# A change to a kernel

A Trainium2 kernel in Tile. Each change is traced through the code before it is run; then its result is given, and at the end why.

## The inputs

From the reference program:

~~~python
D_MODEL = 1024
BATCH = 1
SEQ = 4096
DEPTH = 1
ATTN_HEADS = 8
ATTN_KV_HEADS = 2
ATTN_HEAD_DIM = 64
Q_PER_KV = ATTN_HEADS // ATTN_KV_HEADS
WINDOW = 128
ATTN_BLOCK = WINDOW
ATTN_WIDTH = ATTN_HEADS * ATTN_HEAD_DIM
KV_WIDTH = ATTN_KV_HEADS * ATTN_HEAD_DIM
HGRN_HEADS = 4
HGRN_KEY_DIM = 128
HGRN_VAL_DIM = 128
HGRN_WIDTH = HGRN_HEADS * HGRN_VAL_DIM
HGRN_KEY_WIDTH = HGRN_HEADS * HGRN_KEY_DIM
HGRN_CHUNK = 32
MIX_WIDTH = ATTN_WIDTH + HGRN_WIDTH
IN_SPLITS = [ATTN_WIDTH, KV_WIDTH, KV_WIDTH, HGRN_KEY_WIDTH, HGRN_KEY_WIDTH, HGRN_WIDTH, HGRN_WIDTH]
IN_WIDTH = sum(IN_SPLITS)
N_GROUPS = 4
EXPERTS_PER_GROUP = 8
N_EXPERTS = N_GROUPS * EXPERTS_PER_GROUP
TOP_K = 2
EXPERT_FF = D_MODEL // 4
NORM_EPS = 1e-6
NEG_INF = -1e30
kernel_name = "hymba_swa_sink_hgrn2_hmoe_layer"
_drawn_inputs = setup_inputs
def setup_inputs(seed: int = 0) -> dict:
    key = jax.random.key(seed)
    ks = jax.random.split(key, 24)
    f32 = jnp.float32
    L, D = DEPTH, D_MODEL
    def nrm(k, shape, scale):
        return jax.random.normal(k, shape, f32) * scale
    return {
        "x": nrm(ks[0], (BATCH, SEQ, D), 1.0),
        "c": nrm(ks[1], (BATCH, D), 1.0),
        "ln1_pre": 1.0 + nrm(ks[2], (L, D), 0.02),
        "ln1_post": 1.0 + nrm(ks[3], (L, D), 0.02),
        "ln2_pre": 1.0 + nrm(ks[4], (L, D), 0.02),
        "ln2_post": 1.0 + nrm(ks[5], (L, D), 0.02),
        "w_ada": nrm(ks[6], (L, D, 6 * D), 0.25 * D ** -0.5),
        "b_ada": nrm(ks[7], (L, 6 * D), 0.01),
        "w_in": nrm(ks[8], (L, D, IN_WIDTH), D ** -0.5),
        "attn_sinks": nrm(ks[9], (L, ATTN_HEADS), 0.5),
        "attn_out_norm": 1.0 + nrm(ks[10], (L, ATTN_WIDTH), 0.02),
        "hgrn_lb": nrm(ks[11], (L + 1, HGRN_KEY_WIDTH), 0.1),
        "hgrn_out_norm": 1.0 + nrm(ks[12], (L, HGRN_WIDTH), 0.02),
        "w_out": nrm(ks[13], (L, MIX_WIDTH, D), MIX_WIDTH ** -0.5),
        "w_router_group": nrm(ks[14], (L, D, N_GROUPS), D ** -0.5),
        "b_router_group": nrm(ks[15], (L, N_GROUPS), 0.01),
        "w_router_expert": nrm(ks[16], (L, D, N_EXPERTS), D ** -0.5),
        "b_router_expert": nrm(ks[17], (L, N_EXPERTS), 0.01),
        "w_exp_gate": nrm(ks[18], (L, N_EXPERTS, D, EXPERT_FF), D ** -0.5),
        "w_exp_up": nrm(ks[19], (L, N_EXPERTS, D, EXPERT_FF), D ** -0.5),
        "w_exp_down": nrm(ks[20], (L, N_EXPERTS, EXPERT_FF, D), EXPERT_FF ** -0.5),
    }
def setup_inputs(seed=0):
    import zlib
    import numpy as np
    out = dict(_drawn_inputs(seed))
    spreads = {}
    factors = {'ln1_pre': 4.386,
     'ln1_post': 5.681,
     'ln2_post': 29.891,
     'attn_sinks': 26.608,
     'attn_out_norm': 5.927,
     'hgrn_lb': 8.0,
     'hgrn_out_norm': 7.603,
     'b_router_group': 8.0,
     'b_router_expert': 5.51}
    for name, (base, spread) in spreads.items():
        noise = np.random.default_rng([zlib.crc32(name.encode()), seed]).standard_normal(out[name].shape)
        drawn = base * np.exp(spread * noise) if base else spread * noise
        out[name] = __import__('jax').numpy.asarray(drawn.astype(out[name].dtype))
    for name, factor in factors.items():
        out[name] = (out[name] * factor).astype(out[name].dtype)
    return out
~~~

## The kernel

This version passes the check below. Parts that the changes do not touch are left out, as marked.

~~~python
import math
from contextlib import ExitStack
import concourse.bass as bass
import concourse.tile as tile
from concourse import mybir
from concourse.masks import make_identity
from concourse._compat import with_exitstack
F32 = mybir.dt.float32
F16 = mybir.dt.float16
FR = mybir.dt.float32r
BF = mybir.dt.bfloat16
I32 = mybir.dt.int32
# ... lines 13 to 19 left out
P = 128
D = 1024
# ... lines 22 to 57 left out
        bufs = t.bufs or t.tag_meta.bufs
# ... lines 59 to 104 left out
        psum = any(s[6].space == PSUM for s in rd + wr)
# ... lines 106 to 175 left out
    def __init__(self, clock, pool, shape, dt, name, bufs, more=()):
# ... lines 177 to 180 left out
        self.bufs = len(self.slots)
# ... lines 182 to 207 left out
    def tile(self, shape, dt):
        n = 1
        for d in shape[1:]:
            n *= d
        words = -(-n * SIZE.get(dt, 4) // 4)
        self.used += words
        t = self.flat[:shape[0], self.used - words:self.used].bitcast(dt)
        dims = "abcd"[:len(shape) - 1]
        return t.rearrange("p (%s) -> p %s" % (" ".join(dims), " ".join(dims)), **dict(zip(dims[1:], shape[2:])))
class Layer:
# ... lines 218 to 232 left out
    def copy(self, dst, src, scale=None):
        at, n = self.clock.at, src.free_size()
        if at.get("Activation", 0.0) + n / 1.2 + 50 <= at.get("DVE", 0.0) + n / 0.96 + 66:
            return self.nc.scalar.activation(dst, src, AF.Copy, scale=1.0 if scale is None else scale)
# ... lines 237 to 253 left out
    def rstd(self, pool, ss, n, width, name, bufs=None, also=None):
# ... lines 255 to 263 left out
    def setup(self, ctx):
# ... lines 265 to 273 left out
        self.list_d = d.tile([4 * T, 1], I32, name="list_d")
# ... lines 275 to 277 left out
        cst = self.cst = ctx.enter_context(tc.tile_pool(name="cst", bufs=1))
        self.ident = cst.tile([P, P], F32, name="ident")
        make_identity(nc, self.ident)
        self.mhalf = cst.tile([P, 4], F32, name="mhalf")
        nc.vector.memset(self.mhalf, -0.5)
        self.cum = cst.tile([P, 36], BF, name="cum")
        self.eord = cst.tile([P, 32], I32, name="eord")
        self.place = cst.tile([P, 2, 32], F32, name="place")
        self.pm = cst.tile([32, 32], F32, name="pm")
        self.cap = cst.tile([P, 32], BF, name="cap")
        self.trows = cst.tile([P, 1], I32, name="trows")
        self.spacer = cst.tile([1, 1], F32, name="spacer")
    def pools(self, ctx):
# ... lines 291 to 294 left out
        cst = ctx.enter_context(tc.tile_pool(name="b_c", bufs=1))
        self.gn, self.qsc, self.slope, self.distm = (cst.tile([P, n], F32, name=m) for m, n in (
            ("gn", KC), ("qsc", 4), ("slope", 8), ("distm", 2 * P)))
        self.st2 = {}
    def split16(self, dst_hi, dst_lo, src, scale):
        self.nc.scalar.activation(dst_hi, src, AF.Copy, scale=scale)
        self.nc.vector.scalar_tensor_tensor(dst_lo, src, scale, dst_hi, op0=ALU.mult, op1=ALU.subtract)
    def pow2floor(self, t):
        ti = t.bitcast(I32)
        self.nc.vector.tensor_scalar(ti, ti, 0x7F800000, None, op0=ALU.bitwise_and)
    def start(self, ip, w16h, load_x, h_sum, h_norm, h_flip, h_split, consts):
        nc, a, it, sw, isw, bA, bB, bnd = self.nc, self.a, self.it, self.sw, self.isw, self.bA, self.bB, self.bnd
        ps_j, ps_t, ps_s, ps_o = self.ps
        H, NW = 256, 4
# ... lines 309 to 343 left out
        def high(k, c, eng):
            v = slice(1024 * c, 1024 * c + 1024)
            if eng == "Activation":
                nc.scalar.activation(w16h[:, k, 0, v], wss[k][:, v], AF.Copy, scale=sw[:, k:k + 1])
            else:
                nc.vector.tensor_scalar_mul(w16h[:, k, 0, v], wss[k][:, v], sw[:, k:k + 1])
        def low(k, c):
            v = slice(1024 * c, 1024 * c + 1024)
            nc.vector.scalar_tensor_tensor(w16h[:, k, 1, v], wss[k][:, v], sw[:, k:k + 1], w16h[:, k, 0, v],
                                           op0=ALU.mult, op1=ALU.subtract)
        def ada(c):
            if c % 2 == 0:
                rows.append((ps_s, ps_j)[c // 4].tile([1, 2, H], F32, name=("ps_s", "ps_j")[c // 4]))
            for k in range(KC):
                nc.tensor.matmul(rows[-1][:, c % 2], self.cs[:, k:k + 1], was[c][:, k],
                                 start=(k == 0), stop=(k == KC - 1))
        def flip(i):
            row = ip.tile([1, 2, H], F32, name="row", bufs=2)
            nc.scalar.activation(row[:, 0], rows[i][:, 0], AF.Copy)
# ... lines 363 to 372 left out
        nc.vector.tensor_mul(self.cs, th, cc)
# ... lines 374 to 428 left out
    def feat(self, pool, w, hT, c0):
        pj = pool.tile([P, 2 * P], F32, name="ps_j")
        for k in range(KC):
            for i, (u, v) in enumerate(((0, 0), (0, 1), (1, 0))):
                self.nc.tensor.matmul(pj, w[:, k, u, c0:c0 + P], hT[:, k, v],
# ... lines 434 to 437 left out
    def tok(self, pool, w, hT, t, c0, n):
        pj = pool.tile([P, n], F32, name="ps_j")
        for k in range(KC):
            for i, (u, v) in enumerate(((0, 0), (0, 1), (1, 0))):
                self.nc.tensor.matmul(pj, hT[:, k, v, t * P:(t + 1) * P], w[:, k, u, c0:c0 + n],
# ... lines 443 to 445 left out
    def g_side(self, mp, pool, w16a):
# ... lines 447 to 450 left out
        H = 256
# ... lines 452 to 467 left out
            w = loaded[n]
            yield [w]
            nc.scalar.activation(w, w, AF.Abs, accum_out=am[:, n:n + 1])
            yield 2000.0
        nc.vector.tensor_reduce(sca, am.rearrange("p (k i) -> p k i", i=3), axis=AX.X, op=ALU.add)
        yield
        nc.vector.tensor_mul(sca, sca, self.sw)
        yield
        am = am[:, 0:4]
        nc.vector.tensor_reduce(am[:, 0:1], sca, axis=AX.X, op=ALU.max)
        yield
        nc.gpsimd.partition_all_reduce(am[:, 1:2], am[:, 0:1], P, bass.bass_isa.ReduceOp.max)
        yield
        self.pow2floor(am[:, 1:2])
        nc.vector.tensor_scalar(am[:, 1:2], am[:, 1:2], 2.0 ** -60, 2.0 ** -14, op0=ALU.max, op1=ALU.mult)
        yield
        nc.vector.tensor_mul(self.ita, am[:, 1:2], self.itv)
        self.st2["ita"] = True
        nc.vector.reciprocal(am[:, 2:3], am[:, 1:2])
        yield
        nc.vector.tensor_scalar_mul(sca, self.sw, am[:, 2:3])
        yield
        for k in range(KC):
            for i in range(3):
                load()
                w = loaded[3 * KC + 3 * k + i]
                yield [w]
                sc = sca[:, k:k + 1]
                if i == 2:
                    self.split16(w16a[:, k, 0, 512:], w16a[:, k, 1, 512:], w, sc)
                else:
                    hi, lo = (w16a[:, k, u, 0:512].rearrange("p (j s d) -> p s j d", s=2, d=64)[:, i]
                              for u in range(2))
                    self.split16(hi, lo, w.rearrange("p (j d) -> p j d", d=64), sc)
                yield 2000.0
        self.st2["w16a"] = True
        for n, (i, m, gain, c) in enumerate(mods):
            c0 = m * D + c * H
            acc = mp.tile([P, H], F32, name="m_acc", bufs=1)
            for k in range(KC):
                load()
                w = loaded[6 * KC + n * KC + k]
                yield [w]
                if k == 0:
                    nc.vector.tensor_scalar_mul(acc, w, self.cs[:, 0:1])
                else:
                    nc.vector.scalar_tensor_tensor(acc, w, self.cs[:, k:k + 1], acc, op0=ALU.mult, op1=ALU.add)
                yield 2000.0
            row = mp.tile([1, 2, H], F32, name="m_row", bufs=1)
            nc.scalar.dma_start(row[:, 0], a["b_ada"][:, c0:c0 + H])
            if gain:
                nc.scalar.dma_start(row[:, 1], a[gain][:, c * H:(c + 1) * H])
            yield
            pm = pool.tile([1, H], F32, name="ps_t")
            nc.tensor.matmul(pm, ones, acc, start=True, stop=True)
            r = mp.tile([1, H], F32, name="m_r", bufs=2)
            nc.vector.tensor_add(r, pm, row[:, 0])
            if m == 4:
                nc.vector.scalar_tensor_tensor(r, r, 1.0, row[:, 1], op0=ALU.add, op1=ALU.mult)
            elif gain:
                nc.vector.tensor_mul(r, r, row[:, 1])
            yield
            nc.sync.dma_start(self.mod_d[i][:, c * H:(c + 1) * H], r)
            yield 2000.0
    def sweep1(self, w16a):
        tc, nc, a, T = self.tc, self.nc, self.a, self.T
        NB = 2 * P
        NBLK = T // NB
        with ExitStack() as ctx:
            ent = ctx.enter_context
            cst = ent(tc.tile_pool(name="m_cst", bufs=1))
            sd = ent(tc.tile_pool(name="m_s", bufs=2))
            sm = ent(tc.tile_pool(name="m_sm", bufs=4))
            hp, fq, ik, xp, wp = self.sb
            ps_j, ps_t, ps_s, ps_o = self.ps
            w16 = wp.tile([P, KC, 2, 2048], F16, name="w")
            bA, bB, self.sw, self.isw, self.cs = (cst.tile([P, KC], F32, name=n) for n in ("bA", "bB", "sw", "isw", "cs"))
            self.bA, self.bB = bA, bB
            it = self.it = self.cst.tile([P, 5], F32, name="it")
            itv, ith = self.itv, self.ith = it[:, 0:1], it[:, 2:3]
# ... lines 548 to 554 stand in the diff
            def g_const():
                lbt = cst.tile([P, 2, 4], F32, name="lbt")
                for r in range(2):
# ... lines 558 to 567 stand in the diff
                lw = cst.tile([P, 4, 4], F32, name="lw")
                nc.vector.tensor_max(lw[:, 0], lbt[:, 0], lbt[:, 1])
                nc.vector.tensor_sub(lw[:, 1], lbt[:, 0], lw[:, 0])
                nc.vector.tensor_sub(lw[:, 2], lbt[:, 1], lw[:, 0])
                yield
                nc.scalar.activation(lw[:, 1:3], lw[:, 1:3], AF.Exp)
                yield
                nc.vector.tensor_add(lw[:, 3], lw[:, 1], lw[:, 2])
                yield
                nc.vector.reciprocal(lw[:, 3], lw[:, 3])
                nc.vector.tensor_mul(lw[:, 0], lw[:, 1], lw[:, 3])
                yield
                nc.vector.tensor_scalar(f1, lw[:, 0], -0.5, 0.5, op0=ALU.mult, op1=ALU.add)
                nc.vector.tensor_add(f0, lw[:, 0], f1)
            st = {}
            xf = a["x"][0]
            def load_x(b):
                for t in range(2):
                    x = xp.tile([P, D], F32, name="x", bufs=3)
                    nc.sync.dma_start(x, xf[(2 * b + t) * P:(2 * b + t + 1) * P, :])
                    st["x", 2 * b + t] = x
            def h_sum(b):
                ss = st["ss", b] = sm.tile([P, 2], F32, name="ssx")
                if b:
                    hT = st["h", b] = hp.tile([P, KC, 2, NB], F16, name="hT", bufs=2)
                for t in range(2):
                    junk = (hT[:, 2 * t:2 * t + 2].rearrange("p k u n -> p (k u n)") if b else
                            fq.tile([P, 4 * NB], F32, name="fs", bufs=2))
                    nc.scalar.activation(junk, st["x", 2 * b + t], AF.Square, accum_out=ss[:, t:t + 1])
            def h_norm(b, r, t):
                x = st["x", 2 * b + t]
                nc.vector.tensor_scalar_mul(x, x, r[:, t:t + 1])
            def h_flip(b, kk):
                pt = st["pt", b, kk] = ps_t.tile([P, 2, NB], F32, name="ps_t")
                for k2 in range(2):
                    for t in range(2):
                        k = 2 * kk + k2
                        nc.tensor.transpose(pt[:, k2, t * P:(t + 1) * P],
                                            st["x", 2 * b + t][:, k * P:(k + 1) * P], self.ident)
            def h_split(b, kk):
                hT = st["h", b]
                hf = sd.tile([P, 2, NB], F32, name="hf", bufs=2)
                for k2 in range(2):
                    k = 2 * kk + k2
                    nc.vector.tensor_scalar(hf[:, k2], st["pt", b, kk][:, k2], bA[:, k:k + 1], bB[:, k:k + 1],
                                            op0=ALU.mult, op1=ALU.add)
                yield [hf]
                nc.scalar.activation(hT[:, 2 * kk:2 * kk + 2, 0], hf, AF.Copy)
                yield
                nc.gpsimd.tensor_tensor(hT[:, 2 * kk:2 * kk + 2, 1], hf, hT[:, 2 * kk:2 * kk + 2, 0],
                                        op=ALU.subtract)
            def g_h(b, delay):
                yield delay
                yield [st["x", 2 * b], st["x", 2 * b + 1]]
                h_sum(b)
                yield
                r = self.rstd(sm, st["ss", b], 2, D, "rx")
                yield
                for t in range(2):
                    h_norm(b, r, t)
                    yield
                for kk in range(KC // 2):
                    yield ["ps_t", st["x", 2 * b], st["x", 2 * b + 1]]
                    h_flip(b, kk)
                    yield from h_split(b, kk)
                    yield
                yield from h_done(b)
            def h_done(b):
                hT = st["hT", b] = st["h", b]
                yield [hT]
                nc.sync.dma_start(self.hT_d[b], hT)
            def first_norm():
                r = self.rstd(sm, st["ss", 0], 2, D, "rx")
                for t in range(2):
                    h_norm(0, r, t)
            def first_split(kk):
                if not kk:
                    st["h", 0] = hp.tile([P, KC, 2, NB], F16, name="hT", bufs=2)
                for _ in h_split(0, kk):
                    pass
                if kk + 2 < KC // 2:
                    h_flip(0, kk + 2)
            def g_in(b):
                while ("hT", b) not in st:
                    yield WAIT
                hT = st["hT", b]
                yield [hT]
                while b >= 2 and ("o", 2 * b - 3) not in st:
                    yield WAIT
                fs = fq.tile([P, 4, NB], F32, name="fs", bufs=2)
                for h in range(4):
                    yield from self.feat(ps_j, w16, hT, 512 + h * P)
                    th = pp.tile([P, NB], F32, name="th")
                    nc.scalar.activation(th, self.pj, AF.Tanh, scale=ith)
                    nc.vector.tensor_scalar(fs[:, h], th, f1[:, h:h + 1], f0[:, h:h + 1],
                                            op0=ALU.mult, op1=ALU.add)
                st["f", b] = fs
                qs = hg.tile([P, 4, NB], F32, name="qs", bufs=2)
                for h in range(4):
                    yield from self.feat(ps_j, w16, hT, h * P)
                    th = pp.tile([P, NB], F32, name="th")
                    nc.scalar.activation(th, self.pj, AF.Tanh, scale=ith)
                    qh = pp.tile([P, NB], F32, name="qh")
                    nc.vector.tensor_scalar_mul(qh, self.pj, ith)
                    nc.vector.scalar_tensor_tensor(qs[:, h], th, 1.0, qh, op0=ALU.add, op1=ALU.mult)
                st["q", b] = qs
                for t in range(2):
                    n = 2 * b + t
                    yield from self.tok(ps_j, w16, hT, t, 1024, 512)
                    while n >= 3 and ("o", n - 3) not in st:
                        yield WAIT
                    iv = ik.tile([P, 512], F32, name="iv", bufs=3)
                    nc.scalar.activation(iv, self.pj, AF.Copy, scale=itv)
                    st["i", n] = iv
                    yield from self.tok(ps_j, w16, hT, t, 1536, 512)
                    th = pp.tile([P, 512], F32, name="thg")
                    nc.scalar.activation(th, self.pj, AF.Tanh, scale=ith)
                    gv = pp.tile([P, 512], F32, name="gv", bufs=3)
                    nc.vector.tensor_scalar_mul(gv, self.pj, ith)
# ... lines 687 to 693 stand in the diff
                fs = st["f", b]
                lf = t4()
                yield [fs]
                self.load_act_set(5)
                nc.scalar.activation(lf, fs, AF.Ln)
                self.load_act_set(0)
                yield [lf]
                lff = lf.rearrange("p (c h) n -> p c (h n)", c=2)
                rf = reset.rearrange("p c n -> p (c n)")
                for c in range(2):
                    nc.vector.tensor_tensor_scan(lff[:, c], rf, lff[:, c], 0.0, ALU.mult, ALU.add)
                    yield
                bs = lf.rearrange("p h (s n) -> p (h s) n", n=64)
                dt = t4()
                de = dt.rearrange("p h (s n) -> p (h s) n", n=64)
                nc.vector.tensor_tensor(de, bs, bs[:, :, 31:32].to_broadcast([P, 16, 64]), op=ALU.subtract)
                yield
                ed = t4()
                nc.scalar.activation(ed, dt, AF.Exp)
                nc.scalar.activation(dt, dt, AF.Exp, scale=-1.0)
                be = bs.rearrange("p (x s) n -> p x s n", s=2)
                ar = sm.tile([P, 8, 6], F32, name="ar", bufs=2)
                r0, r1 = be[:, :, 0, 31], be[:, :, 1, 31]
                e0, e1 = be[:, :, 0, 63], be[:, :, 1, 63]
                nc.vector.tensor_copy(ar[:, :, 0], r0)
                nc.vector.tensor_add(ar[:, :, 1], r1, e0)
                nc.vector.tensor_sub(ar[:, :, 3], e1, r1)
                nc.vector.tensor_sub(ar[:, :, 2], e0, r0)
                nc.vector.tensor_add(ar[:, :, 4], ar[:, :, 2], r1)
                nc.vector.tensor_add(ar[:, :, 2], ar[:, :, 2], e1)
                nc.vector.tensor_add(ar[:, :, 5], e0, e1)
                nc.vector.tensor_scalar(fs, fs, -1.0, 1.0, op0=ALU.mult, op1=ALU.add)
                yield [ar]
                nc.scalar.activation(ar, ar, AF.Exp)
# ... lines 728 to 754 stand in the diff
                    while ("i", n) not in st:
                        yield WAIT
                    v = st["i", n]
# ... lines 758 to 778 stand in the diff
                        nc.tensor.transpose(pk[:, h], ke[:, 2 * h + t].rearrange("p s n -> p (s n)"), self.ident)
                    keT = hg.tile([P, 4, P], F32, name="keT", bufs=2)
                    self.copy(keT, pk)
                    yield [keT, v]
                    S = st["S"]
                    pS = ps_s.tile([P, 4, P], F32, name="ps_s")
                    for h in range(4):
                        nc.tensor.matmul(pS[:, h], keT[:, h], v[:, h * P:(h + 1) * P], start=True, stop=True)
                    Sn = hg.tile([P, 4, P], F32, name="S", bufs=2)
                    for h in range(4):
                        nc.vector.scalar_tensor_tensor(Sn[:, h], S[:, h], ar[:, 2 * h + t, 5:6], pS[:, h],
                                                       op0=ALU.mult, op1=ALU.add)
                    st["S"] = Sn
                    yield [aT, S]
                    po = ps_o.tile([P, 4, P], F32, name="ps_o")
                    for h in range(4):
                        nc.tensor.matmul(po[:, h], aT[:, h], v[:, h * P:(h + 1) * P], start=True, stop=False)
                        nc.tensor.matmul(po[:, h], qb[:, 2 * h + t], S[:, h], start=False, stop=True)
                    while ("g", n) not in st:
                        yield WAIT
                    gv = st["g", n]
                    o2 = hg.tile([P, 4, P], F32, name="oh", bufs=2)
                    nc.scalar.activation(o2, po, AF.Square)
                    yield [o2, gv]
                    ss = sm.tile([P, 4], F32, name="ssh")
                    nc.vector.tensor_reduce(ss, o2, axis=AX.X, op=ALU.add)
                    o = hg.tile([P, 4, P], F32, name="oh", bufs=2)
                    nc.vector.tensor_tensor(o, po, gv.rearrange("p (h d) -> p h d", h=4), op=ALU.mult)
                    yield [ss]
                    r = self.rstd(sm, ss, 4, P, "rh")
                    yield
                    nc.vector.tensor_tensor(o, o, r.rearrange("p (h o) -> p h o", o=1).to_broadcast([P, 4, P]),
                                            op=ALU.mult)
                    yield
                    nc.sync.dma_start(self.hg_d[n], o.rearrange("p h d -> p (h d)"))
                    st["o", n] = True
            wv = Weave(self.clock)
            with tc.tile_pool(name="i_p", bufs=1) as ip:
                self.start(ip, w16, load_x, lambda: h_sum(0), first_norm,
                           lambda: [h_flip(0, kk) for kk in range(2)], first_split, g_const)
            wv.add(h_done(0))
            pp = ent(tc.tile_pool(name="m_p", bufs=2))
            hg = ent(tc.tile_pool(name="m_hg", bufs=1))
            S0 = hg.tile([P, 4, P], F32, name="S", bufs=2)
            nc.vector.memset(S0, 0.0)
            st["S"] = S0
            load_x(1)
            gside = self.g_side(sd, ps_t, w16a)
            def slice_side(k):
                for _, v in zip(range(k), gside):
                    yield v
            for b in range(NBLK):
                if b + 1 < NBLK:
                    wv.add(g_h(b + 1, 8000.0))
                else:
                    self.load_h(0)
                    wv.add(self.g_dist(sd))
                wv.add(slice_side(-(-424 // NBLK)))
                wv.add(g_hgrn(b))
                wv.run(g_in(b))
                if b + 2 < NBLK:
                    load_x(b + 2)
            def side():
                yield from gside
                st["side"] = True
            def until():
                while ("o", 2 * NBLK - 1) not in st or "side" not in st:
                    yield next(self.q0, WAIT)
            self.wv, self.q0 = wv, self.g_qkv(0, w16a)
            wv.add(side())
            wv.add(self.g_wo())
            wv.run(until())
    c16 = 2.0 ** -19
    def load_h(self, b):
        hT = self.sb[0].tile([P, KC, 2, 2 * P], F16, name="hT", bufs=2)
        self.nc.sync.dma_start(hT, self.hT_d[b])
        self.st2["hT", b] = hT
    def g_qkv(self, b, w16a):
        st, c16, (_, fq, ik, *_), ps_j = self.st2, self.c16, self.sb, self.ps[0]
        hT = st["hT", b]
# ... lines 859 to 877 left out
        qT = fq.tile([P, 4, 2 * P], F32, name="fs", bufs=2)
# ... lines 879 to 885 left out
    def g_dist(self, pool):
# ... lines 887 to 895 left out
        nc.gpsimd.iota(dist, pattern=[[-1, 2 * P]], base=P, channel_multiplier=1,
# ... lines 897 to 907 left out
        nc.vector.tensor_scalar(far, dist, float(P), big[:, 0:1], op0=ALU.is_ge, op1=ALU.mult)
# ... lines 909 to 913 left out
    def g_wo(self):
# ... lines 915 to 924 left out
        for k in range(KC):
            ws = staged[k]
            yield [ws, gn]
            nc.scalar.activation(wo[:, k, 0], ws, AF.Copy, scale=gn[:, k:k + 1])
# ... lines 929 to 933 left out
    def sweep2(self, w16a):
        tc, nc, a, T, NT = self.tc, self.nc, self.a, self.T, self.NT
        NB = 2 * P
        NBLK = T // NB
# ... lines 938 to 940 left out
        with ExitStack() as ctx:
            ent = ctx.enter_context
            cst = ent(tc.tile_pool(name="n_cst", bufs=1, reuse_waits="tile"))
            at = ent(tc.tile_pool(name="n_at", bufs=1, reuse_waits="tile"))
            op = ent(tc.tile_pool(name="n_o", bufs=2, reuse_waits="tile"))
            sm = ent(tc.tile_pool(name="n_sm", bufs=2, reuse_waits="tile"))
# ... lines 947 to 950 left out
            def const(shape, dt, name):
                return cst.tile(shape, dt, name=name)
            sinkb, br = const([P, 8], F32, "sinkb"), const([P, 36], F32, "br")
            G1, A2, B2 = (const([P, D], F32, f"mod{i}") for i in range(3))
            down, idi = const([P, 8], F32, "down"), const([P, NT], I32, "idi")
# ... lines 956 to 964 left out
            for i, t in ((1, A2), (2, B2), (0, G1)):
                nc.sync.dma_start(t, self.mod_d[i].to_broadcast([P, D]))
            nc.sync.dma_start(br[:, 0:4], self.bcast(a["b_router_group"], 4))
            nc.sync.dma_start(br[:, 4:36], self.bcast(a["b_router_expert"], 32))
            def g_const():
                jp = op.tile([P, P], I32, name="xr")
                nc.gpsimd.iota(jp, pattern=[[1, P]], base=0, channel_multiplier=-1)
# ... lines 972 to 975 left out
                nc.gpsimd.iota(down, pattern=[[-1, 8]], base=8, channel_multiplier=0,
                               allow_small_or_imprecise_dtypes=True)
                nc.gpsimd.iota(idi, pattern=[[P, NT]], base=0, channel_multiplier=1)
# ... lines 979 to 998 left out
                nc.scalar.activation(wr16[:, :, 0], wr, AF.Copy, scale=rs[:, 6:7])
# ... lines 1000 to 1010 left out
                filli = op.tile([P, T // 32], I32, name="xr")
# ... lines 1012 to 1016 left out
            def g_attn(n):
# ... lines 1018 to 1029 left out
                for jj in range(2):
                    ps = [ps_s.tile([P, 2, 2 * P], F32, name="ps_s") for _ in range(2)]
                    for j2 in range(2):
                        for g in range(2):
                            r = slice(64 * g, 64 * g + 64)
# ... lines 1035 to 1074 left out
                def tr(g, kb):
# ... lines 1076 to 1082 left out
                    nc.scalar.activation(pT[g, kb][:, 0], pt, AF.Copy)
                    nc.vector.tensor_tensor(pT[g, kb][:, 1], pt, pT[g, kb][:, 0], op=ALU.subtract)
                mixa = mix[:, 0:512].rearrange("p (h d) -> p h d", d=64)
                def pv(g):
# ... lines 1087 to 1093 left out
                    nc.scalar.activation(o, po[:, :, 1], AF.Copy)
                    yield [mix]
                    nc.vector.tensor_tensor(o, po[:, :, 0], o, op=ALU.add)
                    nc.vector.tensor_tensor(o, o, den[:, 1, 4 * g:4 * g + 4].rearrange("p (h o) -> p h o", o=1)
                                            .to_broadcast([P, 4, 64]), op=ALU.mult)
# ... lines 1099 to 1120 left out
                for kk in (1, 0):
# ... lines 1122 to 1130 left out
                    nc.scalar.activation(hi, pt, AF.Copy)
# ... lines 1132 to 1154 left out
            def g_post(n):
# ... lines 1156 to 1191 left out
                def half(kk):
# ... lines 1193 to 1197 left out
                    nc.scalar.activation(hi, pt, AF.Copy, scale=hsc)
# ... lines 1199 to 1230 left out
            def g_route(m):
# ... lines 1232 to 1235 left out
                def tile(shape, dt, name, bufs=1):
                    return st["end", m].tile(shape, dt) if end else rt.tile(shape, dt, name=name, bufs=bufs)
                lg = st["lgs", m][:, :B]
                l4 = lg[:, :, 0:4]
                def bc(v, n):
                    return v.rearrange("p (b o) -> p b o", o=1).to_broadcast([P, B, n])
                def first(dst, s, v, vmax, n, fi):
                    d = down[:, 8 - n:][:, None, :].to_broadcast([P, B, n])
# ... lines 1244 to 1268 left out
                nc.vector.tensor_tensor(et, lg[:, :, 4:36].rearrange("p b (g e) -> p b e g", g=4),
                                        g1[:, :, None, :].to_broadcast([P, B, 8, 4]), op=ALU.mult)
# ... lines 1271 to 1286 left out
                for c in range(2):
                    nc.vector.tensor_tensor(oh[:, c].rearrange("p b (g e) -> p b g e", g=4),
                                            g1.rearrange("p b (g o) -> p b g o", o=1).to_broadcast([P, B, 4, 8]),
                                            o8[:, c][:, :, None, :].to_broadcast([P, B, 4, 8]), op=ALU.mult)
# ... lines 1291 to 1299 left out
                nc.tensor.matmul(pr, ones, cum[:, None, :].to_broadcast([P, B, 36]), start=False, stop=B == 1)
                for j in range(B - 1):
                    nc.tensor.matmul(pr[:, j + 1:], ones, mm[:, j:j + 1].to_broadcast([P, B - 1 - j, 36]),
# ... lines 1303 to 1306 left out
                cs = tile([P, 36], BF, "cs")
                with nc.allow_low_precision("small integers"):
                    nc.vector.tensor_reduce(cs, mm.rearrange("p b e -> p e b"), axis=AX.X, op=ALU.add)
# ... lines 1310 to 1325 left out
                sl = tile([P, 3, RB], I32, "sl", 2)[:, :, :B]
# ... lines 1327 to 1338 left out
                nc.vector.tensor_add(cum, cum, cs)
# ... lines 1340 to 1354 left out
            def g_order():
                scratch = hp.tile([P, KC, 2, NB], F16, name="hT", bufs=2)
# ... lines 1357 to 1359 left out
                ei, ef = cut(32, 2, I32), cut(32, 2)
                nc.gpsimd.iota(ei[:, 0:1], pattern=[[0, 1]], base=0, channel_multiplier=1)
                col, g32 = cut(32, 32), cut(32, 32)
                nc.gpsimd.iota(col, pattern=[[1, 32]], base=0, channel_multiplier=0,
                               allow_small_or_imprecise_dtypes=True)
                nc.gpsimd.iota(g32.rearrange("p (g e) -> p g e", e=8), pattern=[[1, 4], [0, 8]], base=0,
                               channel_multiplier=0, allow_small_or_imprecise_dtypes=True)
                pi, pj, pt = cut(P, 1, I32), cut(P, 1), cut(P, 1)
                nc.gpsimd.iota(pi, pattern=[[0, 1]], base=0, channel_multiplier=1)
# ... lines 1369 to 1407 left out
                nc.vector.tensor_copy(ew, ef[:, 0:1].to_broadcast([32, P]))
                yield free
                pm4 = cut(32, P)
                nc.vector.tensor_copy(pm4.rearrange("p (r j) -> p r j", j=4),
                                      pm.rearrange("p (r o) -> p r o", o=1).to_broadcast([32, 32, 4]))
# ... lines 1413 to 1443 left out
            nc.vector.tensor_copy(w, counts().to_broadcast([32, P]))
# ... lines 1445 to 1449 left out
    def order(self, cp, rp, rps):
# ... lines 1451 to 1457 left out
        oi = rp.tile([P, 32], I32, name="oi")
# ... lines 1459 to 1464 left out
        self.nover = cp.tile([P, 1], I32, name="nover")
# ... lines 1466 to 1478 left out
        self.tokid = cp.tile([P, P], I32, name="tok")
        nc.vector.tensor_scalar_min(self.tokid, pt[:, 0], float(T - 1))
        yield
        self.yrow = cp.tile([P, P], I32, name="yrow")
        nc.vector.tensor_tensor(self.yrow.rearrange("p (g n) -> p g n", g=4),
                                pt[:, 1].rearrange("p (g n) -> p g n", g=4),
                                gbase[:, 0:4].rearrange("p (g o) -> p g o", o=1).to_broadcast([P, 4, 32]),
# ... lines 1486 to 1488 left out
        self.last = cp.tile([P, 2, 4], I32, name="last")
        nc.vector.tensor_copy(self.last, pt[:, 0:2, P - 4:])
    def over(self, rp):
        nc, T, oc, eid = self.nc, self.T, self.oc, self.place[:, 0]
        pi = rp.tile([P, 1], I32, name="pi")
        nc.gpsimd.iota(pi, pattern=[[0, 1]], base=0, channel_multiplier=1)
# ... lines 1495 to 1507 left out
        nc.vector.tensor_tensor(o2[:, 2].rearrange("p (g e) -> p g e", g=4),
                                oh.rearrange("p (g e) -> p g e", g=4),
                                self.gbase[:, 0:4].rearrange("p (g o) -> p g o", o=1).to_broadcast([P, 4, 8]),
# ... lines 1511 to 1515 left out
    def list_rows(self, cp, rp):
# ... lines 1517 to 1519 left out
        nc.gpsimd.iota(q, pattern=[[P, NT]], base=0, channel_multiplier=1,
# ... lines 1521 to 1523 left out
        gi = rp.tile([P, 4], I32, name="gi")
# ... lines 1525 to 1531 left out
        other = cp.tile([P, 4], I32, name="other")
# ... lines 1533 to 1538 left out
        nc.vector.scalar_tensor_tensor(out, gid[:, 3:4].to_broadcast([P, 4]), float(T), of[:, 0],
# ... lines 1540 to 1549 left out
        for i in range(3):
            t = rp.tile([P, NT], F32, name="tq")
            nc.vector.tensor_scalar(t, q, gbase[:, i + 1:i + 2], step[:, i:i + 1], op0=ALU.is_ge, op1=ALU.mult)
# ... lines 1553 to 1555 left out
        self.lrow = cp.tile([P, NT], I32, name="lrow")
        nc.vector.tensor_copy(self.lrow, row)
    def experts(self):
# ... lines 1559 to 1563 left out
        with ExitStack() as ctx:
# ... lines 1565 to 1591 left out
            def act(pg, pu, C):
# ... lines 1593 to 1595 left out
                nc.scalar.activation(av[:, 0, :C], th, AF.Copy, scale=0.5)
# ... lines 1597 to 1599 left out
            def x_chunk(xc, xg, k, C):
# ... lines 1601 to 1605 left out
                nc.scalar.activation(xc[:, 0, :C], px[:, :C], AF.Copy)
# ... lines 1607 to 1630 left out
            def down(avs, wd, j, m, y, wgt, other=None):
                for c in range(2):
# ... lines 1633 to 1639 left out
                    v = slice(c * 512, c * 512 + 512)
# ... lines 1641 to 1680 left out
            with tc.For_i(0, n_over, 1) as it:
                pidx = self.over(rp)
                of = fp.tile([P, 3], F32, name="of")
                nc.sync.dma_start(of, self.over_d[bass.ds(it, 1), :].to_broadcast([P, 3]))
                oi = fp.tile([P, 4], I32, name="oi")
# ... lines 1686 to 1702 left out
                def split(t, i, f):
                    v, part = pieces(t, ws[i % 2], i, f)
                    for hi, lo, src in part:
                        nc.scalar.activation(hi, src, AF.Copy)
# ... lines 1707 to 1724 left out
            eord = cp.tile([P, 32], I32, name="eord")
            nc.gpsimd.tensor_copy(eord, self.eord)
            G2 = cp.tile([P, D], F32, name="G2")
            nc.scalar.dma_start(G2, self.mod_d[3].to_broadcast([P, D]))
# ... lines 1729 to 1739 left out
            def g_hi():
                for r, i, f in places:
# ... lines 1742 to 1747 left out
                    for p in part:
                        yield ["Activation"]
                        nc.scalar.activation(p[0], p[2], AF.Copy)
# ... lines 1751 to 1833 left out
            ti = cp.tile([P, NT], I32, name="ti")
            def g_list():
# ... lines 1836 to 1840 left out
                none = fp.tile([P, 1], I32, name="none")
# ... lines 1842 to 1900 left out
def kernel_body(ctx, tc, *args):
# ... lines 1902 to 1906 left out
    with tc.tile_pool(name="wa", bufs=1) as wpa:
# ... lines 1908 to 1936 left out
~~~

## The check

Each version is built for the chip and then run in the instruction-level simulator with its race detector on. The run must end, and the outputs must be finite and agree with the reference within bounds. A version can fail by a data race, a semaphore race, a deadlock, NaN or inf, wrong values, a read of memory that it has not written, or a refusal by the build. The simulator fills memory that was never written with NaN and refuses most reads of bytes that still belong to an earlier tile. Tile gives a tile its slot at its first write; tiles of one tag take their slots in the order in which the code first writes them, while other ready work may be reordered; a deadlock over slots is found when the kernel is built.

## Change 1, to the kernel above

~~~diff
--- before.py
+++ after.py
@@ -548,7 +548,7 @@
             self.sca, self.ita = cst.tile([P, KC], F32, name="sca"), it[:, 4:5]
             self.bnd = cst.tile([P, 2, KC], F32, name="bnd")
             reset = cst.tile([P, 8, 64], F32, name="reset")
-            mask = cst.tile([P, 2, 64], I32, name="mask")
+            mask = cst.tile([P, P], I32, name="mask")
             aTb = [cst.tile([P, 4, P], F32, name=f"aT{i}") for i in range(2)]
             f0 = cst.tile([P, 4], F32, name="f0")
             f1 = cst.tile([P, 4], F32, name="f1")
@@ -558,10 +558,9 @@
                     nc.scalar.dma_start(lbt[:, r], a["hgrn_lb"][r].rearrange("(h p) -> p h", p=P))
                 nc.vector.memset(reset, 1.0)
                 nc.vector.memset(reset[:, :, 0:1], 0.0)
-                ji = cst.tile([P, 64], I32, name="ji")
-                nc.gpsimd.iota(ji, pattern=[[1, 64]], base=0, channel_multiplier=-1)
-                for s in range(2):
-                    nc.vector.tensor_scalar(mask[:, s], ji, -64.0 * s, None, op0=ALU.is_ge)
+                ji = cst.tile([P, P], I32, name="ji")
+                nc.gpsimd.iota(ji, pattern=[[1, P]], base=0, channel_multiplier=-1)
+                nc.vector.tensor_scalar(mask, ji, 0.0, None, op0=ALU.is_ge)
                 for t in aTb:
                     nc.vector.memset(t, 0.0)
                 yield
@@ -687,7 +686,7 @@
                     nc.vector.scalar_tensor_tensor(gv, th, 1.0, gv, op0=ALU.add, op1=ALU.mult)
                     st["g", n] = gv
             def t4():
-                return hg.tile([P, 4, NB], F32, name="t4", bufs=4)
+                return hg.tile([P, 4, NB], F32, name="t4", bufs=5)
             def g_hgrn(b):
                 while b and ("o", 2 * b - 1) not in st or ("f", b) not in st:
                     yield WAIT
@@ -728,27 +727,26 @@
                 while ("q", b) not in st:
                     yield WAIT
                 qs = st["q", b]
+                def halves(t):
+                    return t.rearrange("p h (x s n) -> p (h x) s n", s=2, n=64)
+                def decay(i):
+                    return ar[:, :, i:i + 1].to_broadcast([P, 8, 64])
+                yield [dt]
+                kd = t4()
+                nc.vector.tensor_tensor(kd, fs, dt, op=ALU.mult)
                 yield [ed, qs]
-                nc.vector.tensor_mul(qs, qs, ed)
-                yield [dt, qs]
-                k4 = fs.rearrange("p h (x s n) -> p (h x) s n", s=2, n=64)
-                d4 = dt.rearrange("p h (x s n) -> p (h x) s n", s=2, n=64)
-                kh = hg.tile([P, 8, 3, 64], F32, name="kh")
+                kh, qd, q4, e4 = halves(kd), halves(t4()), halves(qs), halves(ed)
+                nc.vector.tensor_tensor(q4[:, :, 1], q4[:, :, 1], e4[:, :, 1], op=ALU.mult)
+                yield
+                nc.vector.tensor_tensor(qd[:, :, 0], q4[:, :, 0], e4[:, :, 0], op=ALU.mult)
+                yield
+                nc.vector.tensor_tensor(qd[:, :, 1], q4[:, :, 1], decay(4), op=ALU.mult)
+                yield
+                ke, qb = halves(t4()), halves(t4())
                 for s in range(2):
-                    nc.vector.tensor_tensor(kh[:, :, 2 * s], k4[:, :, s], d4[:, :, s], op=ALU.mult)
+                    nc.vector.tensor_tensor(ke[:, :, s], kh[:, :, s], decay(2 + s), op=ALU.mult)
                     yield
-                nc.vector.tensor_tensor(kh[:, :, 1], kh[:, :, 0],
-                                        ar[:, :, 4:5].to_broadcast([P, 8, 64]), op=ALU.mult)
-                yield
-                ke = t4().rearrange("p h (x s n) -> p (h x) s n", s=2, n=64)
-                qb = t4().rearrange("p h (x s n) -> p (h x) s n", s=2, n=64)
-                q4 = qs.rearrange("p h (x s n) -> p (h x) s n", s=2, n=64)
-                for s in range(2):
-                    nc.vector.tensor_tensor(ke[:, :, s], kh[:, :, 2 * s],
-                                            ar[:, :, 2 + s:3 + s].to_broadcast([P, 8, 64]), op=ALU.mult)
-                    yield
-                    nc.vector.tensor_tensor(qb[:, :, s], q4[:, :, s],
-                                            ar[:, :, s:s + 1].to_broadcast([P, 8, 64]), op=ALU.mult)
+                    nc.vector.tensor_tensor(qb[:, :, s], (q4 if s else qd)[:, :, s], decay(s), op=ALU.mult)
                     yield
                 for t in range(2):
                     n = 2 * b + t
@@ -758,21 +756,18 @@
                     pa = ps_s.tile([P, 4, P], F32, name="ps_s")
                     for h in range(4):
                         x = 2 * h + t
-                        kx = kh[:, x].rearrange("p s n -> p (s n)")
-                        for s in range(2):
-                            m = 32 + 64 * s
-                            nc.tensor.matmul(pa[0:m, h, 64 * s:64 * s + 64], kx[:, 64 * s:64 * s + m], q4[:, x, s],
-                                             start=True, stop=True)
-                            nc.tensor.matmul(pa[m:m + 32, h, 64 * s + 32:64 * s + 64],
-                                             kx[:, 64 * s + m:64 * s + m + 32], q4[:, x, s, 32:],
+                        for c in range(4):
+                            q = (qd[:, x].rearrange("p s n -> p (s n)")[:, 32 * c:] if c < 2 else
+                                 q4[:, x, 1, 32 * c - 64:])
+                            nc.tensor.matmul(pa[32 * c:32 * c + 32, h, 32 * c:],
+                                             kh[:, x, c // 2, 32 * (c % 2):32 * (c % 2) + 32], q,
                                              start=True, stop=True)
                     aT = aTb[t]
-                    for s in range(2):
-                        m, c0 = 32 + 64 * s, 64 * s
-                        for r, cs in ((slice(0, m), slice(c0, c0 + 64)), (slice(m, m + 32), slice(c0 + 32, c0 + 64))):
-                            nc.vector.copy_predicated(
-                                aT[r, :, cs], mask[r, s, cs.start - c0:][:, None, :]
-                                .to_broadcast([r.stop - r.start, 4, cs.stop - cs.start]), pa[r, :, cs])
+                    nc.scalar.activation(aT[0:64, :, 64:], pa[0:64, :, 64:], AF.Copy)
+                    for c in range(4):
+                        r, cs = slice(32 * c, 32 * c + 32), slice(32 * c, 64 + c // 2 * 64)
+                        nc.vector.copy_predicated(
+                            aT[r, :, cs], mask[r, None, cs].to_broadcast([32, 4, cs.stop - cs.start]), pa[r, :, cs])
                     yield 0
                     pk = ps_t.tile([P, 4, P], F32, name="ps_t")
                     for h in range(4):
~~~

### Trace

1. The hunks in order.
   - `mask` goes from `[P, 2, 64]` to `[P, P]` I32 in `m_cst`.
   - `ji` goes from `[P, 64]` to `[P, P]`, with one iota and one compare.
   - `t4` has 5 slots in place of 4, 4096 bytes each per partition, in `m_hg`.
   - The decay hunk drops `kh` `[P, 8, 3, 64]`, adds tiles `kd` and `qd` of tag `t4`, and reorders the products that make `kh`, `q4`, `qd`, `ke`, `qb`.
   - The score hunk issues four matmuls per head into `pa` (tag `ps_s`), one per 32-row quadrant. It then fills `aT` by one ScalarE copy and four `copy_predicated`.

2. Mask. `nc.gpsimd.iota(ji, pattern=[[1, P]], base=0, channel_multiplier=-1)` gives j − p, and `is_ge` 0.0 gives j ≥ p over 128 × 128. The old form gave j + 64s ≥ p for column 64s + j, the same set. `mask` and `ji` are written whole before any read, and both lie in SBUF, where GpSimd may write.

3. Space. `mask` stays 512 bytes, `ji` gains 256, `kh` gave back 6144 and `t4` takes 4096: a net fall of 1792 bytes once `m_hg` is open. While `i_p` is open and `m_hg` is not, `m_cst` is 256 bytes larger. The contents of `i_p` are left out, so that total cannot be formed.

4. Do the decays still agree? Let b0, b1 be the cumulated logs in the two halves, r0, r1 their values at 31, and e0, e1 at 63. `ed` = exp(b − r) and `dt` = exp(r − b). From the printed lines `ar` holds exp of: 0: r0; 1: r1 + e0; 2: e0 − r0 + e1; 3: e1 − r1; 4: e0 − r0 + r1; 5: e0 + e1.
   - `kd` = k·exp(r − b) for both halves, seen through `kh`.
   - `q4` half 1 becomes q·exp(b1 − r1) in place; half 0 stays raw.
   - `qd` half 0 = q·exp(b0 − r0). `qd` half 1 = `q4` half 1 times `decay(4)` = q·exp(b1 + e0 − r0).
   - `ke` half 0 uses `decay(2)`: exp(e0 + e1 − b0). Half 1 uses `decay(3)`: exp(e1 − b1). Both are right.
   - `qb` half 0 is `qd` half 0 times `decay(0)`: exp(b0). Half 1 is `q4` half 1 times `decay(1)`: exp(b1 + e0). Right. The selector `(q4 if s else qd)` skips raw `q4` half 0, so nothing reads an undecayed query.

5. Scores. A key of half 0 against a query of half 0 gives exp(b0q − b0k). Against half 1 it gives exp(b1 + e0 − r0 + r0 − b0) = exp(b1 + e0 − b0), which is what the old block 1 of `kh` gave. Keys of half 1 meet `q4` half 1: exp(b1q − b1k). All three agree with the old algebra.

6. Does moving `decay(4)` from key to query overflow or lose range? The exponent of `qd` half 1, b1 + e0 − r0, is a sum of non-positive logs, so the factor is at most 1. `kd` has the factors that the old blocks 0 and 2 had. With `decay(4)` itself in range, an underflow in `qd` could matter only with a key factor near the fp32 maximum, where `kd` itself would be near overflow, in the old form too.

7. Matmul shapes, by hand.
   - c = 0: stationary `kh[:, x, 0, 0:32]`, moving `qd` flat 0:128, out `pa[0:32, h, 0:128]`.
   - c = 1: key columns 32:64, moving 32:128 (96), out `pa[32:64, h, 32:]` (96).
   - c = 2: `kh[:, x, 1, 0:32]`, moving `q4[:, x, 1, 0:]` (64), out `pa[64:96, h, 64:]` (64).
   - c = 3: `kh[:, x, 1, 32:64]`, moving `q4[:, x, 1, 32:]` (32), out `pa[96:128, h, 96:]` (32).
   
   All counts agree, and x = 2h + t reaches 7 of 8. Output starts at 0/32/64/96 are legal column tiles.

8. Does `start=True` harm a neighbour? `pa` is 4·128·4 = 2048 bytes, one bank, and heads share bank × quadrant. The Trainium skill's PSUM page says such a matmul clears bits over the bank in the written quadrants, not data. Every group here is a single matmul with `stop=True`, so no later addition depends on a cleared bit. Every matmul has all 128 rows of contraction, so no two row tiles meet in one bank.

9. Reads of `pa`. ScalarE takes rows 0:64, columns 64:128: rows 0:32 were written over 0:128, rows 32:64 over 32:128. The predicated copies take (rows 0:32, 0:64), (32:64, 32:64), (64:96, 64:128), (96:128, 96:128). Each lies inside a written rectangle. `aT` receives exactly the causal part; the rest keeps the zeros of `nc.vector.memset(t, 0.0)`, since mask and rectangles are fixed. Rows 0:64 against columns 64: need no mask, because j ≥ 64 > p.

10. Can ScalarE and VectorE read that one bank together? A read against a read also collides. Both go through the tile `pa`, and the framework serializes same-bank pairs of two engines within a tensor. The writes into `aT` are disjoint: columns 64: on ScalarE for rows 0:64, columns below 64 on VectorE there. The next block's write into `aTb[t]` against the `po` matmuls is a tracked reuse.

11. Operand legality. `copy_predicated` has an SBUF mask and a PSUM source, one PSUM tensor. Output and mask both start at 32c. `mask[r, None, cs]` puts an inserted axis and two real slices into one index, where the old line used two. Its shape is [32, 1, n], broadcast to [32, 4, n] with n = 64, 32, 64, 32. Printed lines such as `cum[:, None, :]` show None is accepted; the slicing itself is the only novelty.

12. Slots of `t4`. First writes per block: `lf`, `dt`, `ed`, `kd`, `qd`, `ke`, `qb`, seven tiles over five slots. `ke` is the sixth and can take the slot of `lf`, whose last reads are the additions into `ar`. `qb` is the seventh and can take `dt`'s slot, whose last read is the product into `kd`, already earlier. In block 1 `lf` takes the slot of `ed` (last read: `qd` half 0); `dt` and `ed` take those of `kd` and `qd`, read last by block 0's score matmuls. `kd` and `qd` take those of `ke` and `qb`, read by transposes and `po` matmuls. The guard `("o", 2 * b - 1) not in st` makes all of those issued code before block 1 starts. No first write waits on a later tile, in middle and last blocks alike.

13. `fs` and `qs`: `fs` is read last by `kd`, and `qs` by score matmuls and `qb`. `g_in` holds block b until `("o", 2 * b - 3)`, the second half of block b − 2, so two slots suffice. The removed `yield [dt, qs]` was a pacing hint; data order comes from tile tracking.

14. Weighing. Algebra, rectangles, bits and slots all close. The riskiest new access is ScalarE reading `pa[0:64, :, 64:]` beside VectorE. Its data is closed by the c = 0 and c = 1 matmuls into `pa[32 * c:32 * c + 32, h, 32 * c:]`, and its bank by same-tensor serialization. Small doubts remain over the index form and the 256 bytes beside `i_p`. The forecast is a pass.

Verdict before the run: it passes the check (chance of passing: 89 in 100).

### Result

The version passed the check. It also gave the right result on a Trainium2 chip.

## Why change 1 passed

A near version read memory that it had not written, or went out of bounds:

~~~text
RuntimeError: Attempt to read data for psum tensor ps_s_919 (id: 24) accessed memory that's partially uninitialized
~~~

From that version to this one:

~~~diff
--- before.py
+++ after.py
@@ -764,7 +764,9 @@
                                              start=True, stop=True)
                     aT = aTb[t]
-                    for r, c0 in ((slice(0, 64), 0), (slice(64, P), 64)):
-                        nc.vector.copy_predicated(aT[r, :, c0:], mask[r, None, c0:].to_broadcast([64, 4, P - c0]),
-                                                  pa[r, :, c0:])
+                    nc.scalar.activation(aT[0:64, :, 64:], pa[0:64, :, 64:], AF.Copy)
+                    for c in range(4):
+                        r, cs = slice(32 * c, 32 * c + 32), slice(32 * c, 64 + c // 2 * 64)
+                        nc.vector.copy_predicated(
+                            aT[r, :, cs], mask[r, None, cs].to_broadcast([32, 4, cs.stop - cs.start]), pa[r, :, cs])
                     yield 0
                     pk = ps_t.tile([P, 4, P], F32, name="ps_t")
~~~

The easiest place to break was the read-back of `pa`. The matmul for c writes `pa[32 * c:32 * c + 32, h, 32 * c:]`, so rows 32:64 hold nothing below column 32 and rows 96:128 nothing below column 96.

The near version copied by 64-row halves, `pa[r, :, c0:]` with c0 = 0 or 64. It therefore read rows 32:64 at columns 0:32 and rows 96:128 at columns 64:96, which no matmul of this tile writes. The mask is zero there, since j < p, but the source is read all the same. The message says the read of `ps_s_919` hit memory that is "partially uninitialized". It names no instruction, but the differing lines make these the likely blocks. The rule, that a predicate does not excuse a read of unwritten PSUM, comes from the message.

The passing version reads by quadrant. `cs = slice(32 * c, 64 + c // 2 * 64)` gives columns 0:64, 32:64, 64:128 and 96:128, each starting where its matmul starts. The part of rows 0:64 from column 64 on is wholly causal, so an unmasked `AF.Copy` takes it, and c = 0 and c = 1 wrote all of it. The skipped corners of `aT` keep the zeros of `nc.vector.memset(t, 0.0)`. The moved decay leaves every score product equal in exact arithmetic.

The trace in hindsight. Step 9 decided it: it matched every read of `pa` to a written rectangle, the very point where the near version failed, and noted that the rest of `aT` keeps its zeros. Recounted: the net fall of 1792 bytes, the seven `t4` tiles over five slots, and widths 64, 32, 64, 32 all hold. The result settles the doubts of step 14, the index `mask[r, None, cs]` and the 256 bytes beside `i_p`, whose total rested on left-out lines. Step 10 rested on same-tensor serialization of bank accesses; the clean simulator run and the right result on the chip agree with it.

To carry over. When matmuls write only a staircase of a PSUM tile, check each later read, a predicated copy included, against the written rectangles quadrant by quadrant; a zero mask did not excuse the read in the simulator.
